# A change to a kernel

A Trainium2 kernel in raw Bass. Each change is traced through the code before it is run; then its result is given, and at the end why.

## The inputs

From the reference program:

~~~python
D_MODEL = 1024
BATCH = 1
SEQ = 512
DEPTH = 1
CHUNK = 64
D_RNN = 1024
RNN_BLOCKS = 16
RNN_BLOCK_DIM = D_RNN // RNN_BLOCKS
CONV_WIDTH = 4
LRU_C = 8.0
N_HEADS = 16
N_KV_HEADS = 4
HEAD_DIM = 64
D_ATTN = N_HEADS * HEAD_DIM
D_KV = N_KV_HEADS * HEAD_DIM
IDX_HEADS = 8
IDX_DIM = 64
TOPK_MAX = 256
D_FF = 4 * D_MODEL
N_BRANCHES = 2
EPS = 1e-6
SPLITS = (D_RNN, D_RNN, D_ATTN, D_KV, D_KV, IDX_HEADS * IDX_DIM, IDX_DIM, IDX_HEADS, N_BRANCHES * D_MODEL)
D_IN = D_RNN + D_RNN + D_ATTN + D_KV + D_KV + IDX_HEADS * IDX_DIM + IDX_DIM + IDX_HEADS + N_BRANCHES * D_MODEL
MEM_LEN = 256
GLA_HEADS = 4
GLA_DK = 64
GLA_DV = 128
GLA_RANK = 16
GLA_TAU = 16.0
GLA_CHUNK = 64
SWA_HEADS = 8
SWA_KV_HEADS = 2
SWA_DH = 64
WINDOW = 128
REL_BUCKETS = 32
REL_MAX_DIST = 128
CROSS_HEADS = 4
CROSS_DH = D_MODEL // CROSS_HEADS
D_FF_2 = 2816
CONV_WIDTH_2 = 3
GLA_KW = GLA_HEADS * GLA_DK
GLA_VW = GLA_HEADS * GLA_DV
SWA_QW = SWA_HEADS * SWA_DH
SWA_KVW = SWA_KV_HEADS * SWA_DH
def setup_inputs(seed=0):
    out = dict(first_inputs(seed))
    for name, value in second_inputs(seed + 1).items():
        if name != "x":
            out[name + "_2"] = value
    return out
def setup_inputs(seed=0):
    import zlib
    import numpy as np
    out = dict(_drawn_inputs(seed))
    spreads = {}
    factors = {'norm1_w': 3.591,
     'rg_ba': 8.0,
     'rg_bx': 8.0,
     'q_norm_w': 8.0,
     'k_norm_w': 8.0,
     'idx_k_norm_w': 6.307,
     'gate_b': 8.0,
     'norm2_w': 2.814,
     'norm_mix_2': 4.761,
     'b_alpha_2': 3.636,
     'gla_gain_2': 8.0,
     'sinks_2': 45.048,
     'norm_cross_2': 8.0,
     'norm_mem_2': 8.0,
     'norm_ffn_2': 15.76,
     'conv_b_2': 32.405,
     'norm_final_2': 8.076}
    for name, (base, spread) in spreads.items():
        noise = np.random.default_rng([zlib.crc32(name.encode()), seed]).standard_normal(out[name].shape)
        drawn = base * np.exp(spread * noise) if base else spread * noise
        out[name] = __import__('jax').numpy.asarray(drawn.astype(out[name].dtype))
    for name, factor in factors.items():
        out[name] = (out[name] * factor).astype(out[name].dtype)
    return out
~~~

## The kernel

This version passes the check below. Parts that the changes do not touch are left out, as marked.

~~~python
from contextlib import ExitStack
import numpy as np
import concourse.bass as bass
from concourse import mybir
F32 = mybir.dt.float32
F32R = mybir.dt.float32r
BF16 = mybir.dt.bfloat16
I32 = mybir.dt.int32
ALU = mybir.AluOpType
ACT = mybir.ActivationFunctionType
AX = mybir.AxisListType.X
ds = bass.ds
P = 128
T = 512
D = 1024
KT = D // P
QT = T // P
MEM = 256
EPS = 1e-6
SLOTS = 4
J_IK = 0
J_IQ = 1
J_K = 5
J_V = 7
J_Q = 9
J_RNN = 17
J_MIX = 33
J_G1 = 49
J_OA = 57
J_OUT = 65
J_FF = 73
J_IN2 = 137
J_OUT2 = 156
J_QC = 164
J_MEM = 172
J_OC = 188
J_FF2 = 196
FF2_GROUPS = (8, 8, 6)
J_END = J_FF2 + 2 * sum(FF2_GROUPS) + 8 * len(FF2_GROUPS)
assert J_END % SLOTS == 0
VEC = {}
NVEC = 0
# ... lines 43 to 48 left out
UNSEEN = -2.0e38
TAKEN = -3.0e38
TOP_K = 128
SEL_ROWS = 32
Y_ATT = 9
MASKED = -1.0e30
GELU_A = 0.7978845608028654
GELU_B = 0.044715
class Steps:
    def __init__(self, eng, sem):
        self.eng, self.sem, self.n, self.more = eng, sem, 0, 0
    def did(self, ins):
        ins.then_inc(self.sem, 1)
        self.n += 1
    def wait(self):
        self.eng.wait_ge(self.sem, self.more + self.n)
    def enter(self, i, per):
        self.more = self.more + i * per
        return self.n
    def leave(self, began, count, per, more):
        assert self.n - began == per, (self.n - began, per)
        self.n, self.more = began + per * count, more
def heads_of_tile(t):
    return (t, 4 + t) if t < 4 else (4 + t, 8 + t)
def build(nc, w_all, x_t, mem_t, vecs, consts, sel_c, rg_w, consts2, row_table, out):
    with ExitStack() as ctx:
        def sb(name, shape, dt=F32):
            return ctx.enter_context(nc.sbuf_tensor(name, shape, dt))
        def sem(name):
            return ctx.enter_context(nc.semaphore(name))
# ... lines 79 to 98 left out
        sq = sb("sq", [P, 2, T])
        acc = sb("acc", [P, T])
        row = acc
        rstd = sb("rstd", [P, T])
        arena = sb("arena", [P, 38, T])
        x = arena[:, 30:38, :]
        def tiles(i, n=1):
            return arena[:, i:i + n, :]
        def flat(ap):
            return ap.rearrange("p a b -> p (a b)")
        p1 = tiles(0, 17)
        score = tiles(17, 3)
        kz = tiles(20, 4)
        vz = tiles(24, 4).rearrange("p g (t c) -> p g t c", c=P)
        keep = flat(tiles(28, 2)).bitcast(BF16).rearrange("p (t c) -> p t c", c=T)
        ikz = tiles(30, 2)
        rel = tiles(32, 2)
        q_raw = tiles(9, 8)
        y_att = tiles(Y_ATT, 8)
        prob = tiles(30, 4)
        prob_t = tiles(34, 4)
        q_now = tiles(17, 2)
        mix = tiles(0, 8)
        gate = arena[:, 19, :]
        sg1 = tiles(20, 8)
        act_t = tiles(0, 2)
        act_s = tiles(2, 2)
        PAD = 8
        rx = [flat(tiles(32, 2))[:, 0:PAD + T], flat(tiles(34, 2))[:, 0:PAD + T]]
        rg = [arena[:, 0, :], arena[:, 1, :]]
        rc = [arena[:, 2, :], arena[:, 3, :]]
# ... lines 130 to 134 left out
        in2 = tiles(0, 19)
        in2_tile = [12] + list(range(12)) + list(range(13, 19))
        c2 = flat(tiles(27, 2))
        w_alpha = c2[:, 0:256]
        rel_rows = c2[:, 256:384]
        bucket = c2[:, 384:768]
        g_qd = tiles(19, 4)
        g_ki = tiles(23, 2)
        g_ke = tiles(25, 2).rearrange("p a b -> p (a b)").rearrange("p (t c) -> p t c", c=256)
        g_bc = tiles(27, 2)
        g_e = arena[:, 29, :]
        g_vt = [arena[:, i, :].rearrange("p (t c) -> p t c", c=P) for i in (27, 28, 29, 0)]
        g_st = flat(tiles(4, 4)).rearrange("p (a n c) -> p a n c", a=2, c=P)
        g_at = [arena[:, i, :] for i in (1, 2, 3, 12)]
        g_o = tiles(23, 4)
        s_kz = tiles(2, 2)
        s_vz = tiles(17, 2).rearrange("p g (t c) -> p g t c", c=P)
        s_bias = flat(tiles(4, 4)).rearrange("p (h c) -> p h c", c=256)
        s_toep = flat(tiles(19, 4)).rearrange("p (h c) -> p h c", c=256)
        s_p = [flat(tiles(i, 2)).rearrange("p (n c) -> p n c", c=256) for i in (19, 21)]
        s_pt = [flat(tiles(i, 2)).rearrange("p (n c) -> p n c", c=P) for i in (27, 0)]
        s_y = tiles(13, 4)
        row_sb = arena[:, 29, :]
        c_q = tiles(0, 8)
        c_k = flat(tiles(8, 4)).rearrange("p (k c) -> p k c", c=MEM)
        c_v = flat(tiles(12, 4)).rearrange("p (e c) -> p e c", c=D)
        c_p = [flat(tiles(i, 2)).rearrange("p (n c) -> p n c", c=MEM) for i in (22, 24)]
        c_pt = [tiles(20, 2), tiles(26, 2)]
        c_vt = flat(tiles(16, 4)).rearrange("p (k c) -> p k c", c=MEM)
        memx = flat(tiles(20, 4)).rearrange("p (k c) -> p k c", c=MEM)
        rstd_m = arena[:, 28, 0:MEM]
# ... lines 166 to 170 left out
        job_ps = [ctx.enter_context(nc.psum_tensor(f"job{i}", [P, T], F32)) for i in range(2)]
        s_ps = [ctx.enter_context(nc.psum_tensor(f"score{i}", [P, T], F32)) for i in range(3)]
        t_ps = [ctx.enter_context(nc.psum_tensor(f"turn{i}", [P, T], F32)) for i in range(2)]
        o_ps = ctx.enter_context(nc.psum_tensor("o", [P, T], F32))
# ... lines 175 to 178 left out
        SEMS = {}
        def s(name):
            if name not in SEMS:
                SEMS[name] = sem(name)
            return SEMS[name]
        def vcol(name, i=0, n=1):
            if isinstance(i, int):
                return vec[:, VEC[name] + i:VEC[name] + i + n]
            return vec[:, ds(i + VEC[name], n)]
        def at(t, i):
            return t[:, i, :] if isinstance(i, int) else flat(t[:, ds(i, 1), :])
        block = ctx.enter_context(nc.Block())
        @block.sync
        def _(sp):
            for sl in range(SLOTS):
                if sl >= 1:
                    sp.wait_ge(x_landed[sl], 16)
                sp.dma_start(raw[:, sl], w_all[sl]).then_inc(raw_landed[sl], 16)
            with sp.Fori(1, J_END // SLOTS) as i:
                for sl in range(SLOTS):
                    sp.wait_ge(s("lo_ready"), i * SLOTS + (sl + 1 - SLOTS))
                    sp.dma_start(raw[:, sl], w_all[ds(i * SLOTS + sl, 1)].rearrange("a p c -> p (a c)")).then_inc(
                        raw_landed[sl], 16)
        @block.gpsimd
        def _(pool):
            nc.gpsimd.memset(rbuf[:], 0.0).then_inc(s("zeroed"), 1)
            with pool.Fori(0, J_END // SLOTS) as i:
                for sl in range(SLOTS):
                    pool.wait_ge(s("hi_ready"), i * SLOTS + (sl + 1))
                    nc.gpsimd.tensor_tensor(w_lo[:, sl], raw[:, sl], w_hi[:, sl].bitcast(F32),
                                            ALU.subtract).then_inc(s("lo_ready"), 1)
# ... lines 210 to 220 left out
        def stat_cols(c):
            return {2: rbuf[:, :, 0:20], 5: rbuf[:, :, 0:8], 7: rbuf[:, 0:2, 0:2]}.get(c, rbuf[:, :, 0:2])
        @block.tensor
        def _(pe):
            mm, tp = nc.tensor.matmul, nc.tensor.transpose
            def block_of(k, kts, hi, lo, n=T, last=7):
                sl, ps = k % SLOTS, job_ps[k % 2]
                for kt in kts:
                    c = slice(kt * P, kt * P + P)
                    mm(ps[:, 0:n], w_hi[:, sl, c], hi[:, kt, 0:n], start=kt == 0, stop=False)
                    mm(ps[:, 0:n], w_hi[:, sl, c], lo[:, kt, 0:n], start=False, stop=False)
                    ins = mm(ps[:, 0:n], w_lo[:, sl, c], hi[:, kt, 0:n], start=False, stop=kt == last)
                return ins
            def open_job(k, m=0):
                pe.wait_ge(s("lo_ready"), 4 * m + (k + 1))
                if not (isinstance(m, int) and k + 4 * m < 2):
                    pe.wait_ge(s("job_taken"), 4 * m + (k - 1))
            def job(k, hi, lo, m=0, n=T, last=7, tiles_ready=None):
                open_job(k, m)
                if tiles_ready is None:
                    block_of(k, range(last + 1), hi, lo, n, last).then_inc(s("job_done"), 1)
                    return
                counts, base = tiles_ready
                for kt in range(last + 1):
                    pe.wait_ge(counts, base + kt + 1)
                    ins = block_of(k, [kt], hi, lo, n, last)
                ins.then_inc(s("job_done"), 1)
            def sum_stat(src, col, rhs):
                for t in range(QT):
                    ins = mm(sums[:, t, col:col + 2], src[:, t * P:t * P + P], rhs, start=True, stop=True)
                return ins
            def turn_stat(c):
                pe.wait_ge(s("st_inv"), c + 1)
                for t in range(QT):
                    ins = tp(s_ps[2][:, t * P:t * P + P], rbuf[:, t, :], ident)
                ins.then_inc(s("st_turn"), 1)
            def spread(t, ps):
                return mm(ps, sel[:, t, :], row[0:SEL_ROWS, :], start=True, stop=True)
            def norm_stat(c, n):
                pe.wait_ge(s("acc_done"), 8 * n + 8)
                sum_stat(acc, 0, ones2).then_inc(s("st_sum"), 1)
            def norm_spread(c, k=None, hi=None, lo=None, n=T):
                if k is not None:
                    open_job(k)
                    block_of(k, range(0, 4), hi, lo, n)
                turn_stat(c)
                if k is not None:
                    block_of(k, range(4, 6), hi, lo, n)
                pe.wait_ge(s("st_row"), c + 1)
                spread(0, t_ps[0][:]).then_inc(s("norm_spread"), 1)
                if k is not None:
                    block_of(k, range(6, 8), hi, lo, n).then_inc(s("job_done"), 1)
# ... lines 273 to 281 left out
            for t in range(QT):
                ins = tp(t_ps[1][:, t * P:t * P + P], p1[:, 0, t * P:t * P + P], ident)
            ins.then_inc(s("iw_turned"), 1)
            pe.wait_ge(s("st_row"), 2)
            pe.wait_ge(s("rstd_ready"), 1)
            spread(0, t_ps[0][:]).then_inc(s("qk_spread"), 1)
            job(J_IQ + 3, a_hi, a_lo)
            job(J_K, a_hi, a_lo)
            job(J_K + 1, a_hi, a_lo)
            pe.wait_ge(s("ik_landed"), 16)
            pe.wait_ge(s("job_taken"), 5)
            for n in range(24):
                t, h = 1 + n // 8, n % 8
                if n >= 3:
                    pe.wait_ge(s("idx_relu"), n - 2)
                mm(s_ps[n % 3][:, 0:P * (t + 1)], p1[:, J_IQ + h // 2, t * P:t * P + P],
                   ikz[:, h % 2, 0:P * (t + 1)], start=True, stop=True).then_inc(s("idx_mm"), 1)
            job(J_V, a_hi, a_lo)
            job(J_V + 1, a_hi, a_lo)
            pe.wait_ge(s("qk_sq"), 2)
            sum_stat(sq[:, 1], 0, halves).then_inc(s("qk_sum"), 1)
            with pe.Fori(0, 2) as i:
                for k in range(4):
                    job(J_Q + k, a_hi, a_lo, m=i)
                    pe.wait_ge(s("qk_sq"), 4 * i + (k + 3))
                    for t in range(QT):
                        ins = mm(o_ps[:, ds(i * 8 + (t * 32 + 2 * k + 2), 2)], sq[:, k % 2, t * P:t * P + P],
                                 halves, start=True, stop=True)
                    ins.then_inc(s("qk_sum"), 1)
            turn_v = [t_ps[0], t_ps[1]]
            pe.wait_ge(s("iw_ready"), 1)
            for c in range(2):
# ... lines 314 to 323 left out
            for n in range(10):
                if n >= 4:
                    pe.wait_ge(s("qk_normed"), n - 3)
                spread(n, (t_ps + s_ps)[n % 4][:]).then_inc(s("qk_spread"), 1)
            def rnn_gates(u, i):
                pe.wait_ge(s("conv_done"), i * 2 + (u + 1))
                pe.wait_ge(s("rgw_landed"), (i + 1) * 16)
                for c in range(2):
                    ins = mm(rnn_ps[u][c][:], rgw[:, u, c * P:c * P + P], rc[u], start=True, stop=True)
                ins.then_inc(s("rnn_mm"), 1)
            def rnn_body(i, ahead):
                job(J_RNN + 2, a_hi, a_lo, m=i)
                job(J_RNN + 3, a_hi, a_lo, m=i)
                rnn_gates(0, i)
                if ahead:
                    job(J_RNN + 4, a_hi, a_lo, m=i)
                    rnn_gates(1, i)
                    job(J_RNN + 5, a_hi, a_lo, m=i)
# ... lines 342 to 345 left out
            def head(kvt, i, hh):
# ... lines 347 to 350 left out
                def scores(qt, ps):
                    w = P * (qt + 1)
                    mm(ps[:, 0:w], identb[:], keep[:, qt, 0:w], start=True, stop=False)
                    mm(ps[:, 0:w], q_now[:, u, qt * P:qt * P + P], kz[:, 2 * kvt + half, 0:w],
                       start=False, stop=True).then_inc(s("att_mm"), 1)
                if half == 0:
                    pe.wait_ge(s("q_copied"), i * 2 + (kvt * 4 + u + 1))
# ... lines 358 to 399 left out
            def jobs8(k, hi, lo, m=0, tiles_ready=None, n=T, last=7):
                with pe.Fori(0, 2) as i:
                    for c in range(4):
                        job(k + c, hi, lo, m=i + m, n=n, last=last, tiles_ready=tiles_ready if c == 0 else None)
# ... lines 404 to 420 left out
            def in2_jobs(first, n):
                for k in range(J_IN2 + first, J_IN2 + first + n):
                    job(k, b_hi, b_lo)
# ... lines 424 to 427 left out
            pe.wait_ge(s("c2_landed"), 16)
            pe.wait_ge(s("job_taken"), J_IN2 + 1)
            mm(s_ps[2][:, 0:384], rel_rows, bucket, start=True, stop=True).then_inc(s("rel_mm"), 1)
            for c in range(2):
                ins = mm(s_ps[c][:], w_alpha[:, c * P:c * P + P], in2[:, 12, :], start=True, stop=True)
            ins.then_inc(s("gla_z"), 1)
            in2_jobs(3, 7)
            pe.wait_ge(s("job_taken"), J_IN2 + 9)
            for h in range(4):
                if h == 2:
# ... lines 438 to 450 left out
            def gla_products(h):
                for t in range(QT):
                    c = slice(t * P, t * P + P)
                    ins = mm((s_ps + s_ps)[h][:, c], g_ki[:, h // 2, c], g_qd[:, h, c], start=True, stop=True)
                ins.then_inc(s("gla_att"), 1)
# ... lines 456 to 473 left out
            for h in range(4):
# ... lines 475 to 478 left out
                if h >= 2:
                    pe.wait_ge(s("go_ready"), h - 1)
                for t in range(QT):
                    c = slice(t * P, t * P + P)
# ... lines 483 to 489 left out
            for h in range(4):
                pe.wait_ge(s("go_sq"), h + 1)
                if h == 0:
                    pe.wait_ge(s("go_ready"), 4)
                ins = sum_stat(sq[:, h % 2], 2 * h, ones2)
                ins.then_inc(s("st_sum") if h == 3 else s("go_sum"), 1)
            pe.wait_ge(s("job_taken"), J_OUT2)
            for t in range(QT):
                ins = tp(t_ps[0][:, t * P:t * P + P], in2[:, 18, t * P:t * P + P], ident)
            ins.then_inc(s("sv_turned"), 1)
            def bias_band(c):
                mm(t_ps[(c + 1) % 2][:], flip, s_toep[:, 2 * c:2 * c + 2, :], start=True, stop=True).then_inc(
                    s("bias_mm"), 1)
            def go_spread(h):
                spread(h, job_ps[h % 2][:]).then_inc(s("go_spread"), 1)
            pe.wait_ge(s("toep_landed"), 16)
            bias_band(0)
            turn_stat(5)
            pe.wait_ge(s("swa_values"), 1)
            bias_band(1)
            for c in (2, 3):
                pe.wait_ge(s("bias_ready"), c - 1)
                bias_band(c)
            banks = ((s_ps[0], s_ps[1]), (s_ps[2], o_ps))
            def swa_scores(n):
                t, half = n // 2, n % 2
                if n >= 2:
                    pe.wait_ge(s("swa_s"), n - 1)
                for b in range(QT):
                    k0 = max(b - 1, 0) * P
                    c0 = b % 2 * 256 + (P if b == 0 else 0)
                    ins = mm(banks[n % 2][b // 2][:, c0:b % 2 * 256 + 256], in2[:, 13 + t, b * P:b * P + P],
                             s_kz[:, half, k0:(b + 1) * P], start=True, stop=True)
                ins.then_inc(s("swa_mm"), 1)
            pe.wait_ge(s("swa_keys"), 1)
            swa_scores(0)
            pe.wait_ge(s("st_row"), 6)
            go_spread(0)
            go_spread(1)
            swa_scores(1)
            for h in (2, 3):
                pe.wait_ge(s("go_normed"), h - 1)
                go_spread(h)
            for n in range(8):
                t, half = n // 2, n % 2
                pe.wait_ge(s("swa_prob"), n + 1)
                if n >= 1:
                    pe.wait_ge(s("swa_pt"), 2 * n)
                for c in range(2):
                    for b in (2 * c, 2 * c + 1):
                        for e in range(2):
                            if b == 0 and e == 0:
                                continue
                            ins = tp(t_ps[c][:, (b % 2 * 2 + e) * P:(b % 2 * 2 + e + 1) * P],
                                     s_p[n % 2][:, b, e * P:e * P + P], ident)
                    ins.then_inc(s("swa_turn"), 1)
                if n < 6:
                    swa_scores(n + 2)
                pe.wait_ge(s("swa_pt"), 2 * n + 2)
                if n == 0:
                    pe.wait_ge(s("go_normed"), 4)
                if half == 0 and t >= 2:
                    pe.wait_ge(s("swa_out"), t - 1)
                for b in range(QT):
                    for e in range(2):
                        if b == 0 and e == 0:
                            continue
                        ins = mm(job_ps[t % 2][:, b * P:b * P + P], s_vz[:, half, b - 1 + e, :],
                                 s_pt[n % 2][:, 2 * b + e, :], start=half == 0 and b == 0,
                                 stop=half == 1 and b == 3 and e == 1, skip_group_check=True)
                ins.then_inc(s("swa_pv"), 1)
            pe.wait_ge(s("swa_out"), 4)
            jobs8(J_OUT2, a_hi, a_lo, tiles_ready=(s("y2lo_ready"), 0))
# ... lines 563 to 579 left out
            def cross_scores(c):
                if c >= 2:
                    pe.wait_ge(s("cr_exp"), 4 * (c - 1))
                for q in range(QT):
                    for e in range(2):
                        ins = mm(banks[c % 2][q // 2][:, q % 2 * 256:q % 2 * 256 + 256],
                                 c_q[:, 2 * c + e, q * P:q * P + P], c_k[:, 2 * c + e, :],
                                 start=e == 0, stop=e == 1)
                ins.then_inc(s("cr_mm"), 1)
# ... lines 589 to 648 left out
        def _(act):
            fn = nc.scalar.activation
            def split(k, m=0):
                sl = k % SLOTS
                act.wait_ge(raw_landed[sl], 16 * m + 16 * (k // SLOTS + 1))
                if not (isinstance(m, int) and k + 4 * m < SLOTS):
                    act.wait_ge(s("job_done"), 4 * m + (k - 3))
                fn(w_hi[:, sl], raw[:, sl], ACT.Copy).then_inc(s("hi_ready"), 1)
            def root(c):
                act.wait_ge(s("st_ms"), c + 1)
                fn(stat_cols(c), stat_cols(c), ACT.Sqrt).then_inc(s("st_root"), 1)
            def rows(c):
                act.wait_ge(s("st_turn"), c + 1)
                fn(row[:], s_ps[2][:], ACT.Copy).then_inc(s("st_row"), 1)
            def take_rstd(n, dst=None, w=T):
                act.wait_ge(s("norm_spread"), n)
                fn(rstd[:] if dst is None else dst, t_ps[0][:, 0:w], ACT.Copy).then_inc(s("rstd_ready"), 1)
            def square_tile(n, f, src):
                if 8 * n + f >= 2:
                    act.wait_ge(s("acc_done"), max(8 * n + f - 1, 1))
                fn(sq[:, f % 2, :], src, ACT.Square).then_inc(s("sq_ready"), 1)
            def prep(n, f, name, hi):
                square_tile(n, f, x[:, f, :])
                fn(hi[:, f, :], x[:, f, :], ACT.Copy, scale=vcol(name, f)).then_inc(s("xhi_ready"), 1)
            def load_x():
                for c in range(4):
                    act.dma_start(x[:, 2 * c:2 * c + 2, :],
                                  x_t[2 * c:2 * c + 2].rearrange("k p t -> p k t")).then_inc(x_landed[c], 16)
# ... lines 677 to 680 left out
            act.wait_ge(s("vec_landed"), 16)
            fn(small[:, 0:8], vcol("lam", 0, 8), ACT.Abs).then_inc(s("lam_step"), 1)
            act.wait_ge(s("lam_step"), 1)
            fn(small[:, 0:8], small[:, 0:8], ACT.Exp, scale=-1.0).then_inc(s("lam_step"), 1)
            act.wait_ge(s("lam_step"), 2)
            fn(small[:, 0:8], small[:, 0:8], ACT.Ln, bias=1.0).then_inc(s("lam_step"), 1)
            for f in range(8):
                act.wait_ge(x_landed[f // 2], 16)
                fn(a_hi[:, f, :], x[:, f, :], ACT.Copy, scale=vcol("norm1", f)).then_inc(s("xhi_ready"), 1)
                if f == 0:
                    split(0)
# ... lines 692 to 696 left out
            split(4)
            rows(0)
            take_rstd(1)
            split(5)
            act.wait_ge(s("job_taken"), 1)
            act.wait_ge(s("acc_done"), 8)
            fn(sq[:, 0, :], p1[:, 0, :], ACT.Square).then_inc(s("qk_sq"), 1)
            split(6)
            root(1)
            rows(1)
            act.wait_ge(s("iw_turned"), 1)
            fn(iw, t_ps[1][:].rearrange("p (t c) -> p t c", c=P)[:, :, 64:72], ACT.Copy,
               scale=float((64 ** -0.5) * (8 ** -0.5))).then_inc(s("iw_ready"), 1)
            split(7)
            act.wait_ge(s("ik_normed"), 1)
            act.dma_start(ikz[64:128, 1, :], ikz[0:64, 0, :]).then_inc(s("ik_landed"), 16)
            split(8)
            split(9)
            for n in range(24):
                t = 1 + n // 8
                act.wait_ge(s("idx_mm"), n + 1)
                if n >= 2:
                    act.wait_ge(s("idx_acc"), n - 1)
                fn(rel[:, n % 2, 0:P * (t + 1)], s_ps[n % 3][:, 0:P * (t + 1)], ACT.Relu).then_inc(s("idx_relu"), 1)
                if n == 12:
                    act.wait_ge(s("job_taken"), J_K + 1)
                    fn(sq[:, 1, :], p1[:, J_K, :], ACT.Square).then_inc(s("qk_sq"), 1)
            split(10)
            act.wait_ge(s("job_taken"), J_K + 2)
            fn(sq[:, 0, :], p1[:, J_K + 1, :], ACT.Square).then_inc(s("qk_sq"), 1)
            split(11)
            with act.Fori(0, 2) as i:
                for c in range(4):
                    split(J_Q + 3 + c, i)
                    act.wait_ge(s("job_taken"), i * 4 + (J_Q + c + 1))
                    act.wait_ge(s("qk_sum"), i * 4 + (c + 1))
                    fn(sq[:, (c + 1) % 2, :], at(p1, i * 4 + (J_Q + c)), ACT.Square).then_inc(s("qk_sq"), 1)
            act.wait_ge(s("kv_zeroed"), 2)
            for c in range(2):
# ... lines 736 to 743 left out
            def conv_head(u, i):
                act.wait_ge(s("job_taken"), i * 4 + (J_RNN + 2 * u + 1))
                f = i * 2 + u
                fn(rc[u], rx[u][:, PAD:PAD + T], ACT.Identity, scale=vcol("conv_w", f + 24),
                   bias=vcol("conv_b", f)).then_inc(s("conv_head"), 1)
            def gelu_square(u, i):
                act.wait_ge(s("job_taken"), i * 4 + (J_RNN + 2 * u + 2))
                fn(sq[:, u, :], rg[u], ACT.Square).then_inc(s("gelu_sq"), 1)
            def rnn_decay(u, i):
                f, n = i * 2 + u, i * 2 + (u + 1)
                act.wait_ge(s("rnn_mm"), n)
                fn(rr[u], rnn_ps[u][0][:], ACT.Tanh, scale=0.5, bias=half_ba_at(f)).then_inc(s("act_step"), 1)
                fn(ri[u], rnn_ps[u][1][:], ACT.Tanh, scale=0.5, bias=half_bx_at(f)).then_inc(s("rnn_tanh"), 1)
                act.wait_ge(s("rnn_tanh"), n)
                fn(ra[u], rr[u], ACT.Exp, scale=half_lam_at(f), bias=half_lam_at(f)).then_inc(s("act_step"), 1)
                fn(rr[u], rr[u], ACT.Tanh, scale=neg_half_lam_at(f), bias=neg_half_lam_at(f)).then_inc(
                    s("rnn_a"), 1)
            def scol(c0, f):
                return small[:, ds(f + c0, 1)]
            def half_lam_at(f):
                return scol(16, f)
            def neg_half_lam_at(f):
                return scol(24, f)
            def half_ba_at(f):
                return scol(32, f)
            def half_bx_at(f):
                return scol(40, f)
# ... lines 771 to 794 left out
            def q_copy(tile):
                for u in range(2):
                    fn(q_now[:, u, :], at(q_raw, tile + u), ACT.Copy).then_inc(s("q_copied"), 1)
# ... lines 798 to 803 left out
            def two_pairs(kvt, i):
                for hh in range(4):
# ... lines 806 to 824 left out
                    else:
                        act.wait_ge(s("att_pv"), i * 4 + (n + 2))
                        fn(at(arena, f + Y_ATT), o_ps[:], ACT.Copy).then_inc(s("att_out"), 1)
            with act.Fori(0, 2) as i:
                two_pairs(0, i)
# ... lines 830 to 852 left out
            def ff_hidden(c, g, i):
                n = g * 8 + i * 4 + (c + 1)
                act.wait_ge(s("job_taken"), g * 16 + i * 4 + (J_FF + c + 1))
                fn(act_s[:, c % 2, :], act_t[:, c % 2, :], ACT.Square).then_inc(s("ff_sq"), 1)
                fn(at(a_hi, i * 4 + c), act_t[:, c % 2, :], ACT.Square).then_inc(s("fhi_ready"), 1)
# ... lines 858 to 956 left out
            def bias_copy(c):
                act.wait_ge(s("bias_mm"), c + 1)
                fn(s_bias[:, 2 * c:2 * c + 2, :], t_ps[(c + 1) % 2][:].rearrange("p (h c) -> p h c", c=256),
                   ACT.Copy).then_inc(s("bias_ready"), 1)
# ... lines 961 to 969 left out
            def swa_exp(n):
                t, half = n // 2, n % 2
                head = t + 4 * half
                act.wait_ge(s("swa_max"), n + 1)
                fn(w_snk[half], w_max[half], ACT.Exp, bias=vcol("sinks", head)).then_inc(s("swa_exp"), 1)
                for b in range(QT):
                    fn(s_p[half][:, b, :], s_p[half][:, b, :], ACT.Exp, bias=w_max[half][:, b:b + 1],
                       accum_out=w_sum[half][:, b:b + 1]).then_inc(s("swa_exp"), 1)
            def swa_probabilities(n):
                half = n % 2
                act.wait_ge(s("swa_inv"), n + 1)
                for b in range(QT):
                    ins = fn(s_p[half][:, b, :], s_p[half][:, b, :], ACT.Copy, scale=w_inv[half][:, b:b + 1])
                ins.then_inc(s("swa_prob"), 1)
# ... lines 984 to 1018 left out
            for f in range(8):
# ... lines 1020 to 1023 left out
                fn(sq[:, f % 2, 0:MEM], memx[:, f, :], ACT.Square).then_inc(s("memsq"), 1)
                fn(a_hi[:, f, 0:MEM], memx[:, f, :], ACT.Copy, scale=vcol("mem", f)).then_inc(s("memhi"), 1)
            split(J_MEM + 3)
            root(7)
# ... lines 1028 to 1036 left out
            def cross_exp(c):
                act.wait_ge(s("cr_max"), c + 1)
                for q in range(QT):
                    fn(c_p[c % 2][:, q, :], bank2[c % 2][q // 2][:, q % 2 * 256:q % 2 * 256 + 256], ACT.Exp,
                       bias=w_max[c % 2][:, q:q + 1], scale=1 / 16,
                       accum_out=w_sum[c % 2][:, q:q + 1]).then_inc(s("cr_exp"), 1)
            def cross_probabilities(c):
                act.wait_ge(s("cr_inv"), c + 1)
                for q in range(QT):
                    ins = fn(c_p[c % 2][:, q, :], c_p[c % 2][:, q, :], ACT.Copy, scale=w_inv[c % 2][:, q:q + 1])
                ins.then_inc(s("cr_prob"), 1)
# ... lines 1048 to 1069 left out
            def ff2_pair(p, job0, i, f, m):
                for u in range(2):
                    act.wait_ge(s("job_taken"), i * 4 + (job0 + u + 1))
                    col = i * 2 + (22 * u + p)
                    fn(f_c[u], f_u[u][:, PAD:PAD + T], ACT.Identity, scale=vcol("conv_w2", col + 88),
                       bias=vcol("conv_b2", col)).then_inc(s("f_head"), 1)
                act.wait_ge(s("f_conv"), i * 4 + (2 * m + 1))
                fn(f_s, f_c[0], ACT.Silu).then_inc(s("f_silu"), 1)
                act.wait_ge(s("f_prod"), i * 2 + (m + 1))
                fn(at(a_hi, i * 2 + f), f_h, ACT.Copy).then_inc(s("hhi_ready"), 1)
# ... lines 1080 to 1116 left out
        def _(dve):
            v = nc.vector
            st = Steps(dve, s("dve_step"))
            did, settle = st.did, st.wait
            def stt(out_, a, sc, b, op0=ALU.mult, op1=ALU.mult):
                return v.scalar_tensor_tensor(out=out_, in0=a, scalar=sc, in1=b, op0=op0, op1=op1)
            def tt(out_, a, b, op):
                return v.tensor_tensor(out_, a, b, op)
            def ts(out_, a, s1, s2=None, op0=ALU.mult, op1=ALU.bypass):
                if s2 is None:
                    return v.tensor_scalar(out_, a, s1, None, op0)
                return v.tensor_scalar(out_, a, s1, s2, op0, op1)
            def done(k, m=0):
                dve.wait_ge(s("job_done"), 4 * m + (k + 1))
            def take(k, dst, m=0, w=T, by=None):
                done(k, m)
                tt(dst, job_ps[k % 2][:, 0:w], rstd[:] if by is None else by, ALU.mult).then_inc(s("job_taken"), 1)
            def inverse(c, parts):
                dve.wait_ge(s("st_sum"), c + 1)
                for n, (dst, src, a, b) in enumerate(parts):
                    ins = ts(dst, src, a, b, ALU.mult, ALU.add)
                    if n < len(parts) - 1:
                        did(ins)
                ins.then_inc(s("st_ms"), 1)
                dve.wait_ge(s("st_root"), c + 1)
                v.reciprocal(stat_cols(c), stat_cols(c)).then_inc(s("st_inv"), 1)
            def norm_inverse(c):
                inverse(c, [(rbuf[:, :, 0:2], sums[:, :, 0:2], 1.0 / D, EPS)])
            def add_square(n, f):
                dve.wait_ge(s("sq_ready"), 8 * n + f + 1)
                if f == 0:
                    v.tensor_copy(acc[:], sq[:, 0, :]).then_inc(s("acc_done"), 1)
                else:
                    dve.wait_ge(s("acc_done"), 8 * n + f)
                    tt(acc[:], acc[:], sq[:, f % 2, :], ALU.add).then_inc(s("acc_done"), 1)
            def prep(n, f, name, hi, lo):
                add_square(n, f)
                lo_part(n, f, name, hi, lo)
            def lo_part(n, f, name, hi, lo):
                dve.wait_ge(s("xhi_ready"), 8 * n + f + 1)
                stt(lo[:, f, :], x[:, f, :], vcol(name, f), hi[:, f, :].bitcast(F32), ALU.mult,
                    ALU.subtract).then_inc(s("xlo_ready"), 1)
# ... lines 1159 to 1163 left out
                add_square(0, f)
            dve.wait_ge(s("const_landed"), 32)
            v.tensor_copy(identb[:], ident).then_inc(s("identb_ready"), 1)
            did(ts(small[:, 8:16], vcol("lam", 0, 8), -1.0, 0.0, ALU.mult, ALU.max))
            dve.wait_ge(s("lam_step"), 3)
            settle()
            did(tt(small[:, 8:16], small[:, 8:16], small[:, 0:8], ALU.add))
            settle()
            did(ts(half_lam, small[:, 8:16], -4.0))
            did(ts(neg_half_lam, small[:, 8:16], 4.0))
            did(ts(half_ba, vcol("ba", 0, 8), 0.5))
            did(ts(half_bx, vcol("bx", 0, 8), 0.5))
            ts(half_gb, vcol("gate_b", 0, 16), 0.5).then_inc(s("params_ready"), 1)
            v.memset(kz, 0.0).then_inc(s("kv_zeroed"), 1)
            v.memset(vz, 0.0).then_inc(s("kv_zeroed"), 1)
            did(v.memset(ikz, 0.0))
            dve.wait_ge(s("zeroed"), 1)
            norm_inverse(0)
            dve.wait_ge(s("rstd_ready"), 1)
            take(J_IK, p1[:, 0, :])
            take(J_IQ, p1[:, 1, :])
            take(J_IQ + 1, p1[:, 2, :])
            inverse(1, [(rbuf[:, :, 0:2], sums[:, :, 0:2], 1.0 / 64, EPS)])
            take(J_IQ + 2, p1[:, 3, :])
            dve.wait_ge(s("qk_spread"), 1)
            dve.wait_ge(s("job_taken"), 1)
            settle()
            stt(ikz[0:64, 0, :], p1[0:64, 0, :], vcol("ikn")[0:64], t_ps[0][0:64, :]).then_inc(s("ik_normed"), 1)
            for k in (J_IQ + 3, J_K, J_K + 1):
                take(k, p1[:, k, :])
            dve.wait_ge(s("iw_ready"), 1)
            for n in range(24):
                t, h = 1 + n // 8, n % 8
                w = P * (t + 1)
                dve.wait_ge(s("idx_relu"), n + 1)
                if h == 0:
                    ts(score[:, t - 1, 0:w], rel[:, n % 2, 0:w], iw[:, t, h:h + 1]).then_inc(s("idx_acc"), 1)
                else:
                    dve.wait_ge(s("idx_acc"), n)
                    stt(score[:, t - 1, 0:w], rel[:, n % 2, 0:w], iw[:, t, h:h + 1], score[:, t - 1, 0:w],
                        ALU.mult, ALU.add).then_inc(s("idx_acc"), 1)
            dve.wait_ge(s("idx_acc"), 24)
            for t in (1, 2, 3):
# ... lines 1207 to 1232 left out
            for n in range(10):
# ... lines 1234 to 1239 left out
                else:
                    q = p1[:, J_Q + n - 2, :]
                    stt(q, q, vcol("qn"), ps[:]).then_inc(s("qk_normed"), 1)
            def conv_tail(u, i):
                for j in range(3):
                    dve.wait_ge(s("conv_head"), i * 2 + (u + 1)) if j == 0 else settle()
                    ins = stt(rc[u], rx[u][:, PAD - 3 + j:PAD - 3 + j + T], vcol("conv_w", i * 2 + (u + 8 * j)),
                              rc[u], ALU.mult, ALU.add)
                    if j < 2:
                        did(ins)
                ins.then_inc(s("conv_done"), 1)
            def rnn_pair(i, ahead):
# ... lines 1252 to 1265 left out
                for u in range(2):
# ... lines 1267 to 1269 left out
                    settle()
                    stt(rt[u], rt[u], 1.0, rr[u], ALU.add, ALU.mult).then_inc(s("rnn_m"), 1)
                    dve.wait_ge(s("conv_done"), n)
                    did(stt(ri[u], ri[u], 1.0, rc[u], ALU.add, ALU.mult))
# ... lines 1274 to 1278 left out
                for u in range(2):
# ... lines 1280 to 1284 left out
                    settle()
                    stt(rt[u], sq[:, u, :], 0.5, rr[u]).then_inc(s("rnn_y"), 1)
                for u in range(2):
                    n = i * 2 + (u + 1)
# ... lines 1289 to 1303 left out
            for kvt in range(2):
                with dve.Fori(0, 2) as i:
                    began = st.enter(i, 20)
                    for hh in range(4):
                        n, half, f = kvt * 8 + hh, hh % 2, i * 2 + (kvt * 4 + hh // 2)
                        order = (3, 1, 0, 2)
                        def row_max(e):
                            qt = order[e]
                            w, ps = P * (qt + 1), (s_ps[2], s_ps[1], s_ps[2], s_ps[0])[qt]
                            dve.wait_ge(s("att_mm"), i * 16 + (4 * n + e + 1))
                            v.tensor_reduce(nmax[:, qt:qt + 1], ps[:, 0:w], AX, ALU.max,
                                            negate=True).then_inc(s("att_max"), 1)
                        def probabilities(e):
                            qt = order[e]
                            w = P * (qt + 1)
                            dve.wait_ge(s("att_exp"), i * 16 + (4 * n + e + 1))
                            did(v.reciprocal(rinv[:, qt:qt + 1], rsum[:, qt:qt + 1]))
                            settle()
                            ts(prob[:, qt, 0:w], prob[:, qt, 0:w], rinv[:, qt:qt + 1]).then_inc(s("att_prob"), 1)
# ... lines 1323 to 1349 left out
            with dve.Fori(0, 2) as i:
                began = st.enter(i, 0)
                for c in range(4):
# ... lines 1353 to 1355 left out
                    dve.wait_ge(s("sg_ready"), n)
                    stt(at(sg1, f), at(sg1, f), 1.0, job_ps[(J_OA + c) % 2][:], ALU.add, ALU.mult).then_inc(
                        s("job_taken"), 1)
                    dve.wait_ge(s("job_taken"), i * 4 + (J_OA + c + 1))
# ... lines 1360 to 1364 left out
            def add_to_x(k, f):
                done(k)
                tt(x[:, f, :], x[:, f, :], job_ps[k % 2][:], ALU.add).then_inc(s("job_taken"), 1)
                dve.wait_ge(s("job_taken"), k + 1)
# ... lines 1369 to 1372 left out
            def ff_hidden(c, g, i):
                n = g * 8 + i * 4 + (c + 1)
                k, m = J_FF + c, g * 4 + i
                done(k, m)
                if not (isinstance(g, int) and g == 0 and i == 0 and c < 2):
                    dve.wait_ge(s("fhi_ready"), g * 8 + i * 4 + (c - 1))
                stt(act_t[:, c % 2, :], job_ps[k % 2][:], 0.0, rstd[:], ALU.max, ALU.mult).then_inc(
                    s("job_taken"), 1)
                dve.wait_ge(s("fhi_ready"), n)
                tt(at(a_lo, i * 4 + c), act_s[:, c % 2, :], at(a_hi, i * 4 + c).bitcast(F32),
                   ALU.subtract).then_inc(s("flo_ready"), 1)
            def ff_down(c, g, i):
                done(J_FF + 8 + c, g * 4 + i)
                xf = at(x, i * 4 + c)
                tt(xf, xf, job_ps[(J_FF + c) % 2][:], ALU.add).then_inc(s("job_taken"), 1)
# ... lines 1388 to 1409 left out
            def take_in2(first, n=1):
                for k in range(first, first + n):
                    take(J_IN2 + k, in2[:, in2_tile[k], :])
# ... lines 1413 to 1415 left out
            for c in range(2):
                ts(g_bc[:, c, :], s_ps[c][:], vcol("b_alpha", c), 0.0, ALU.add, ALU.min).then_inc(
                    s("z_min"), 1)
            take_in2(3)
# ... lines 1420 to 1440 left out
            for c in range(2):
                take_in2(6 + c)
                dve.wait_ge(s("gla_exp"), 3 * c + 1) if c == 0 else dve.wait_ge(s("gk_end"), 1)
                bc8 = g_bc[:, c, :].rearrange("p (n c) -> p n c", c=64)
                tt(sq[:, 1, :].rearrange("p (n c) -> p n c", c=64),
# ... lines 1446 to 1460 left out
            for h in range(4):
# ... lines 1462 to 1464 left out
                v.copy_predicated(g_at[h].rearrange("p (t c) -> p t c", c=P),
                                  in_chunk.bitcast(I32).unsqueeze(1).to_broadcast([P, QT, P]),
                                  (s_ps + s_ps)[h][:].rearrange("p (t c) -> p t c", c=P)).then_inc(
                    s("at_ready"), 1)
            dve.wait_ge(s("gla_dec"), 1)
# ... lines 1470 to 1473 left out
                    settle()
                if n in (2, 4, 6):
                    take_in2(12 + n // 2)
                for h in range(4):
                    r = slice(64 * (h % 2), 64 * (h % 2) + 64)
                    new, add = g_st[r, h // 2, n + 1, :], t_ps[n % 2][r, h * P:h * P + P]
                    if n == 0:
                        ins = v.tensor_copy(new, add)
                    else:
                        ins = stt(new, g_st[r, h // 2, n, :], g_dec[r, h // 2, n:n + 1], add, ALU.mult, ALU.add)
                    if h < 3:
                        did(ins)
                ins.then_inc(s("state_taken"), 1)
            take_in2(16, 3)
            dve.wait_ge(s("go_ready"), 4)
            did(v.memset(s_kz, 0.0))
            settle()
            did(v.tensor_copy(s_kz[0:64, 0, :], in2[0:64, 17, :]))
            v.tensor_copy(s_kz[64:128, 1, :], in2[64:128, 17, :]).then_inc(s("swa_keys"), 1)
            inverse(5, [(rbuf[:, :, 0:8], sums[:, :, 0:8], 1.0 / P, EPS)])
            dve.wait_ge(s("sv_turned"), 1)
            dve.wait_ge(s("swa_keys"), 1)
            v.memset(s_vz, 0.0).then_inc(s("swa_zero"), 1)
            def go_norm(h):
                dve.wait_ge(s("go_spread"), h + 1)
                did(stt(g_o[:, h, :], g_o[:, h, :], vcol("gla"), job_ps[h % 2][:]))
                dve.wait_ge(s("gr_silu"), h + 1)
                settle()
                tt(g_o[:, h, :], g_o[:, h, :], in2[:, 8 + h, :], ALU.mult).then_inc(s("go_normed"), 1)
            dve.wait_ge(s("bias_ready"), 4)
            for u in range(2):
                did(v.memset(s_p[u][:, 0, 0:P], MASKED))
            banks = ((s_ps[0], s_ps[1]), (s_ps[2], o_ps))
            def swa_max(n):
                t, half = n // 2, n % 2
                head, pp, bank = t + 4 * half, s_p[half], banks[half]
                dve.wait_ge(s("swa_mm"), n + 1)
                if n >= 2:
                    dve.wait_ge(s("swa_turn"), 2 * (n - 1))
# ... lines 1513 to 1516 left out
                stt(pp[:, 2:4, :], bank[1][:].rearrange("p (b c) -> p b c", c=256), 0.125,
                    bias.unsqueeze(1).to_broadcast([P, 2, 256]), ALU.mult, ALU.add).then_inc(s("swa_s"), 1)
                settle()
                dve.wait_ge(s("swa_s"), n + 1)
                did(v.tensor_reduce(w_max[half], pp, AX, ALU.max))
                settle()
                ts(w_max[half], w_max[half], vcol("sinks", head), -1.0, ALU.max, ALU.mult).then_inc(
                    s("swa_max"), 1)
            def swa_inverse(n):
                half = n % 2
                dve.wait_ge(s("swa_exp"), 5 * n + 5)
                did(tt(w_inv[half], w_sum[half], w_snk[half], ALU.add))
                settle()
                v.reciprocal(w_inv[half], w_inv[half]).then_inc(s("swa_inv"), 1)
# ... lines 1531 to 1567 left out
            def cross_max(c):
                dve.wait_ge(s("cr_mm"), c + 1)
                for b in range(2):
                    did(v.tensor_reduce(w_max[c % 2][:, 2 * b:2 * b + 2],
                                        banks[c % 2][b][:].rearrange("p (q c) -> p q c", c=MEM), AX, ALU.max))
                settle()
                ts(w_max[c % 2], w_max[c % 2], -1.0 / 16).then_inc(s("cr_max"), 1)
            def cross_inverse(c):
                dve.wait_ge(s("cr_exp"), 4 * c + 4)
                v.reciprocal(w_inv[c % 2], w_sum[c % 2]).then_inc(s("cr_inv"), 1)
# ... lines 1578 to 1596 left out
            def ff2_pair(p, job0, i, f, m):
                for u in range(2):
                    take(job0 + u, f_u[u][:, PAD:PAD + T], m=i)
                    dve.wait_ge(s("job_taken"), i * 4 + (job0 + u + 1))
                    for j in range(2):
                        dve.wait_ge(s("f_head"), i * 4 + (2 * m + u + 1)) if j == 0 else settle()
                        ins = stt(f_c[u], f_u[u][:, PAD - 2 + j:PAD - 2 + j + T],
                                  vcol("conv_w2", i * 2 + (44 * j + 22 * u + p)), f_c[u], ALU.mult, ALU.add)
# ... lines 1605 to 1639 left out
            for f in range(8):
                stt(o_out[:, f, :], x[:, f, :], vcol("final", f), rstd[:]).then_inc(s("out_ready"), 1)
def pack(w, cols=None):
    k, c = w.shape
    if c % P:
        w = np.concatenate([w, np.zeros((k, P - c % P), w.dtype)], axis=1)
    return w.reshape(k // P, P, -1, P).transpose(2, 1, 0, 3).reshape(-1, P, k)
def columns(a):
    return a.reshape(-1, P).T
def interleave(a, b):
    return np.stack([a, b], axis=1).reshape((-1,) + a.shape[1:])
# ... lines 1651 to 1726 left out
def kernel(**inputs):
    import concourse.bacc as bacc
    from concourse.bass_utils import run_bass_kernel_spmd
    nc = bacc.Bacc("TRN2", target_bir_lowering=False, num_devices=1)
    arrays = {k: np.ascontiguousarray(v) for k, v in layout({k: np.asarray(v) for k, v in inputs.items()}).items()}
    args = {k: nc.dram_tensor(k, v.shape, F32, kind="ExternalInput").ap() for k, v in arrays.items()}
    row_table = nc.dram_tensor("row_table", (8, 384), F32, kind="Internal").ap()
    out = nc.dram_tensor("out_t", (KT, P, T), F32, kind="ExternalOutput").ap()
    build(nc, row_table=row_table, out=out, **args)
    r = run_bass_kernel_spmd(nc, [arrays], core_ids=[0])
    y = np.asarray(r.results[0]["out_t"])
    return np.ascontiguousarray(y.reshape(D, T).T)[None]
~~~

## The check

Each version is built for the chip and then run in the instruction-level simulator with its race detector on. The run must end, and the outputs must be finite and agree with the reference within bounds. A version can fail by a data race, a semaphore race, a deadlock, NaN or inf, wrong values, a read of memory that it has not written, or a refusal by the build. The simulator fills memory that was never written with NaN and refuses most reads of bytes that still belong to an earlier tile.

## Change 1, to the kernel above

~~~diff
--- before.py
+++ after.py
@@ -111,7 +111,7 @@
         kz = tiles(20, 4)
         vz = tiles(24, 4).rearrange("p g (t c) -> p g t c", c=P)
         keep = flat(tiles(28, 2)).bitcast(BF16).rearrange("p (t c) -> p t c", c=T)
-        ikz = tiles(30, 2)
+        ik_rows = arena[:, 30, :]
         rel = tiles(32, 2)
         q_raw = tiles(9, 8)
         y_att = tiles(Y_ATT, 8)
@@ -147,7 +147,6 @@
         g_st = flat(tiles(4, 4)).rearrange("p (a n c) -> p a n c", a=2, c=P)
         g_at = [arena[:, i, :] for i in (1, 2, 3, 12)]
         g_o = tiles(23, 4)
-        s_kz = tiles(2, 2)
         s_vz = tiles(17, 2).rearrange("p g (t c) -> p g t c", c=P)
         s_bias = flat(tiles(4, 4)).rearrange("p (h c) -> p h c", c=256)
         s_toep = flat(tiles(19, 4)).rearrange("p (h c) -> p h c", c=256)
@@ -294,8 +293,9 @@
                 t, h = 1 + n // 8, n % 8
                 if n >= 3:
                     pe.wait_ge(s("idx_relu"), n - 2)
-                mm(s_ps[n % 3][:, 0:P * (t + 1)], p1[:, J_IQ + h // 2, t * P:t * P + P],
-                   ikz[:, h % 2, 0:P * (t + 1)], start=True, stop=True).then_inc(s("idx_mm"), 1)
+                r = slice(64 * (h % 2), 64 * (h % 2) + 64)
+                mm(s_ps[n % 3][:, 0:P * (t + 1)], p1[r, J_IQ + h // 2, t * P:t * P + P],
+                   ik_rows[r, 0:P * (t + 1)], start=True, stop=True).then_inc(s("idx_mm"), 1)
             job(J_V, a_hi, a_lo)
             job(J_V + 1, a_hi, a_lo)
             pe.wait_ge(s("qk_sq"), 2)
@@ -511,22 +511,27 @@
                 pe.wait_ge(s("bias_ready"), c - 1)
                 bias_band(c)
             banks = ((s_ps[0], s_ps[1]), (s_ps[2], o_ps))
-            def swa_scores(n):
+            def swa_block(n, b):
                 t, half = n // 2, n % 2
-                if n >= 2:
-                    pe.wait_ge(s("swa_s"), n - 1)
+                r = slice(64 * half, 64 * half + 64)
+                k0 = max(b - 1, 0) * P
+                c0 = b % 2 * 256 + (P if b == 0 else 0)
+                return mm(banks[half][b // 2][:, c0:b % 2 * 256 + 256], in2[r, 13 + t, b * P:b * P + P],
+                          in2[r, 17, k0:(b + 1) * P], start=True, stop=True)
+            def swa_scores(t):
+                if t >= 1:
+                    pe.wait_ge(s("swa_s"), 2 * t)
                 for b in range(QT):
-                    k0 = max(b - 1, 0) * P
-                    c0 = b % 2 * 256 + (P if b == 0 else 0)
-                    ins = mm(banks[n % 2][b // 2][:, c0:b % 2 * 256 + 256], in2[:, 13 + t, b * P:b * P + P],
-                             s_kz[:, half, k0:(b + 1) * P], start=True, stop=True)
+                    ins = swa_block(2 * t, b)
+                    if b == QT - 1:
+                        ins.then_inc(s("swa_mm"), 1)
+                    ins = swa_block(2 * t + 1, b)
                 ins.then_inc(s("swa_mm"), 1)
-            pe.wait_ge(s("swa_keys"), 1)
+            pe.wait_ge(s("go_ready"), 4)
             swa_scores(0)
             pe.wait_ge(s("st_row"), 6)
             go_spread(0)
             go_spread(1)
-            swa_scores(1)
             for h in (2, 3):
                 pe.wait_ge(s("go_normed"), h - 1)
                 go_spread(h)
@@ -543,8 +548,8 @@
                             ins = tp(t_ps[c][:, (b % 2 * 2 + e) * P:(b % 2 * 2 + e + 1) * P],
                                      s_p[n % 2][:, b, e * P:e * P + P], ident)
                     ins.then_inc(s("swa_turn"), 1)
-                if n < 6:
-                    swa_scores(n + 2)
+                if half == 1 and n < 6:
+                    swa_scores(t + 1)
                 pe.wait_ge(s("swa_pt"), 2 * n + 2)
                 if n == 0:
                     pe.wait_ge(s("go_normed"), 4)
@@ -709,7 +714,7 @@
                scale=float((64 ** -0.5) * (8 ** -0.5))).then_inc(s("iw_ready"), 1)
             split(7)
             act.wait_ge(s("ik_normed"), 1)
-            act.dma_start(ikz[64:128, 1, :], ikz[0:64, 0, :]).then_inc(s("ik_landed"), 16)
+            act.dma_start(ik_rows[64:128, :], ik_rows[0:64, :]).then_inc(s("ik_landed"), 16)
             split(8)
             split(9)
             for n in range(24):
@@ -1176,7 +1181,6 @@
             ts(half_gb, vcol("gate_b", 0, 16), 0.5).then_inc(s("params_ready"), 1)
             v.memset(kz, 0.0).then_inc(s("kv_zeroed"), 1)
             v.memset(vz, 0.0).then_inc(s("kv_zeroed"), 1)
-            did(v.memset(ikz, 0.0))
             dve.wait_ge(s("zeroed"), 1)
             norm_inverse(0)
             dve.wait_ge(s("rstd_ready"), 1)
@@ -1188,7 +1192,7 @@
             dve.wait_ge(s("qk_spread"), 1)
             dve.wait_ge(s("job_taken"), 1)
             settle()
-            stt(ikz[0:64, 0, :], p1[0:64, 0, :], vcol("ikn")[0:64], t_ps[0][0:64, :]).then_inc(s("ik_normed"), 1)
+            stt(ik_rows[0:64, :], p1[0:64, 0, :], vcol("ikn")[0:64], t_ps[0][0:64, :]).then_inc(s("ik_normed"), 1)
             for k in (J_IQ + 3, J_K, J_K + 1):
                 take(k, p1[:, k, :])
             dve.wait_ge(s("iw_ready"), 1)
@@ -1486,13 +1490,9 @@
                 ins.then_inc(s("state_taken"), 1)
             take_in2(16, 3)
             dve.wait_ge(s("go_ready"), 4)
-            did(v.memset(s_kz, 0.0))
-            settle()
-            did(v.tensor_copy(s_kz[0:64, 0, :], in2[0:64, 17, :]))
-            v.tensor_copy(s_kz[64:128, 1, :], in2[64:128, 17, :]).then_inc(s("swa_keys"), 1)
             inverse(5, [(rbuf[:, :, 0:8], sums[:, :, 0:8], 1.0 / P, EPS)])
             dve.wait_ge(s("sv_turned"), 1)
-            dve.wait_ge(s("swa_keys"), 1)
+            dve.wait_ge(s("swa_mm"), 8)
             v.memset(s_vz, 0.0).then_inc(s("swa_zero"), 1)
             def go_norm(h):
                 dve.wait_ge(s("go_spread"), h + 1)
~~~

### Trace

1. The hunks, in order.
- Views: `ikz = tiles(30, 2)` becomes `ik_rows = arena[:, 30, :]`, one tile. `s_kz = tiles(2, 2)` goes.
- PE index scores: operands are cut to 64 partitions, `p1[r, ...]` and `ik_rows[r, ...]`. Output banks are `s_ps[n % 3]`, semaphores `idx_relu` and `idx_mm`.
- PE window scores: `swa_scores(t)` now issues both halves of tile t, reads `in2[r, 17, ...]`, waits `swa_s` at 2t, and increments `swa_mm` twice. The wait on `swa_keys` becomes `go_ready` at 4, and `swa_scores(1)` before the loop goes.
- PE loop: the next scores are issued only at odd n below 6.
- ACT: the DMA copies `ik_rows[0:64, :]` to `ik_rows[64:128, :]`.
- DVE: the memset of `ikz` goes, and `stt` writes `ik_rows[0:64, :]`.
- DVE: the memset of `s_kz`, a `settle()`, the two copies and the `swa_keys` wait go. A wait `swa_mm` at 8 is put before `v.memset(s_vz, 0.0)`.

2. Who writes `ik_rows` before its first read? Partitions 0 to 63 come from the `stt` that increments `ik_normed`. ACT waits `ik_normed` at 1 before the DMA, which writes partitions 64 to 127 and adds 16 to `ik_landed`. PE has `pe.wait_ge(s("ik_landed"), 16)` before n = 0. For n = 0 at t = 1, r is 0:64 and columns are 0:256. For n = 1, r is 64:128. For n = 23, t = 3, r is 64:128 and columns are 0:512. All of these bytes are written. A full 16 on a DMA semaphore means that the data has landed, as the Trainium skill's DMA page says. The removed zeros are not missed, because the halves are no longer multiplied through 128 rows.

3. Does the `stt` overwrite x tile 0, which is arena tile 30, too early? It waits `qk_spread` at 1. PE issues that spread after `rstd_ready` and after index jobs that consumed `a_hi` and `a_lo`, both made from x. Its own `take` of p1 tile 0 is covered by `job_taken` at 1. The old memset wrote the same tile earlier than this write, so the removal only takes an early writer away. `settle()` uses the Python count, which falls by one together with the removed `did`. This part closes.

4. Do the two row tiles collide in PSUM? Even h uses rows 0 to 63 and odd h rows 64 to 127. The Trainium skill's PSUM page says that different row tiles must not write one bank and quadrant at once. Consecutive index products use banks n % 3, so n = 0, 1, 2 are in three banks. n = 3 reuses bank 0 only after `idx_relu` reaches 1, which ACT gives after reading n = 0. In the middle, n = 12 waits for 10, which covers n = 9. The last, n = 23, waits for 21, which covers n = 20. This closes.

5. The window scores use `banks[half]`: half 0 goes to `s_ps[0]` and `s_ps[1]`, half 1 to `s_ps[2]` and `o_ps`. The two row tiles never share a bank. For b = 0, c0 is 128 and k0 is 0, so 128 columns match 128 keys. For b = 3, c0 is 256 and k0 is 256, so 256 columns match keys 256 to 511. The operands of each product start on the same partition, 0 or 64. Shapes close.

6. Are the keys in `in2[:, 17, :]` written before PE reads them? DVE runs `take_in2(16, 3)`, which takes jobs J_IN2 + 16 to J_IN2 + 18 into tiles 16, 17 and 18. PE waits `job_taken` at J_OUT2, which is 156, equal to 137 + 19. That covers all three tiles before `swa_scores(0)`.

7. What else touches tile 17? `s_vz = tiles(17, 2)` covers tiles 17 and 18. The keys are now read in place, so the memset of `s_vz` would erase them. The new line `dve.wait_ge(s("swa_mm"), 8)` guards exactly that. The question is whether 8 can be reached at that point.

8. Count `swa_mm`. `swa_scores(t)` adds 2: one on `if b == QT - 1:` for half 0, one after the loop for half 1. t = 0 gives 2, t = 1 gives 4, t = 2 gives 6 and t = 3 gives 8. So DVE must see all four calls finished.

9. What do the later calls wait for? `if t >= 1: pe.wait_ge(s("swa_s"), 2 * t)` asks for 2, 4 and 6. The increment of `swa_s` is in DVE's `swa_max(n)`, on the `stt` that reads `bank[1]`. `swa_max` is defined after the memset in the DVE program, so its calls stand behind the wait for 8. ScalarE and VectorE run their queues in order, and a wait stops the DVE program there. With `swa_s` at 0, `swa_scores(1)` cannot start. Some lines of `swa_max` are left out, but none can run before its definition.

10. Are there further links? `swa_scores(1)` is called at n = 1 of the PE loop, behind `swa_prob` at 1 and 2. ACT's `swa_probabilities` waits `swa_inv`, which DVE's `swa_inverse` increments, and ACT's `swa_exp` waits `swa_max`. Both DVE helpers come after the blocked wait. At most `swa_mm` is 2.

11. Even 2 may be too high. PE has `pe.wait_ge(s("swa_values"), 1)` after `turn_stat(5)` and before `swa_scores(0)`. The increment of `swa_values` is in left-out lines, so its tie to `swa_zero` is not settled here. The finding does not need it: with `swa_values` met, `swa_mm` stops at 2, and without it at 0. Both are under 8.

12. Could something release DVE before this place? `inverse(5, ...)` needs `st_sum` and `st_root`; PE gives `st_sum` at h = 3 and ACT gives the root after `st_ms`. `sv_turned` is given by PE before the bias bands. So DVE reaches the new wait on every schedule. The removed waits on `swa_keys` leave no unmatched waiter in the printed lines, since PE now waits `go_ready` at 4.

13. Weighing: the indexer half of the change closes on ordering, operands and banks. The window half holds a certain cycle: DVE waits for eight score increments, PE needs `swa_s` from DVE for the third onward. No schedule avoids it, and no earlier race or bad value was found. The forecast is that the run stops with DVE at `swa_mm` 8 and PE stuck at `swa_values` or at `swa_prob` in its loop.

Verdict before the run: it deadlocks (chance of passing: 2 in 100).

### Result

The version deadlocked.

~~~text
DeadlockException: Deadlock detected!
simulate(): machine quiescent with 60 timeline(s) still parked — deadlock:
  core 0 I-10064: parked on SemWait { wait: SyncWait { sync_type: semaphore, id: 173, ant_name: Some("swa_mm"), wait_mode: sem_ge_imm, wait_value: Some(8), wait_reg: None }, receive_overhead_ns: 7 }
  core 0 I-11177: parked on SemWait { wait: SyncWait { sync_type: semaphore, id: 108, ant_name: Some("lo_ready"), wait_mode: sem_ge_reg, wait_value: None, wait_reg: Some("SP_tmp_64") }, receive_overhead_ns: 0 }
  core 0 I-129: parked on SemWait { wait: SyncWait { sync_type: semaphore, id: 110, ant_name: Some("hi_ready"), wait_mode: sem_ge_reg, wait_value: None, wait_reg: Some("Pool_tmp_126") }, receive_overhead_ns: 35 }
[cut]
~~~

## Trying a fix

Steps 7 to 10 found it: I-10064 is DVE at `swa_mm` 8. The repair must part `s_vz` from the keys; freed tiles 2 and 3 do. Also, paired scores overwrite `s_ps[2]` before `st_row` 6, and calls at odd n likely starve an earlier `swa_max(n + 2)`.

~~~diff
--- before.py
+++ after.py
@@ -148,5 +148,5 @@
         g_at = [arena[:, i, :] for i in (1, 2, 3, 12)]
         g_o = tiles(23, 4)
-        s_vz = tiles(17, 2).rearrange("p g (t c) -> p g t c", c=P)
+        s_vz = tiles(2, 2).rearrange("p g (t c) -> p g t c", c=P)
         s_bias = flat(tiles(4, 4)).rearrange("p (h c) -> p h c", c=256)
         s_toep = flat(tiles(19, 4)).rearrange("p (h c) -> p h c", c=256)
@@ -529,6 +529,6 @@
                 ins.then_inc(s("swa_mm"), 1)
             pe.wait_ge(s("go_ready"), 4)
+            pe.wait_ge(s("st_row"), 6)
             swa_scores(0)
-            pe.wait_ge(s("st_row"), 6)
             go_spread(0)
             go_spread(1)
@@ -549,5 +549,5 @@
                                      s_p[n % 2][:, b, e * P:e * P + P], ident)
                     ins.then_inc(s("swa_turn"), 1)
-                if half == 1 and n < 6:
+                if half == 0 and n < 6:
                     swa_scores(t + 1)
                 pe.wait_ge(s("swa_pt"), 2 * n + 2)
@@ -1493,5 +1493,4 @@
             inverse(5, [(rbuf[:, :, 0:8], sums[:, :, 0:8], 1.0 / P, EPS)])
             dve.wait_ge(s("sv_turned"), 1)
-            dve.wait_ge(s("swa_mm"), 8)
             v.memset(s_vz, 0.0).then_inc(s("swa_zero"), 1)
             def go_norm(h):
~~~

Tile 17 keeps the keys, so the memset needs no score count; `go_ready` 4 already guarded tiles 2 and 3 for `s_kz`. `st_row` 6 now protects `s_ps[2]`. Even n supplies each score no later in the PE loop than the first kernel did. The risks are a left-out `rows(5)` standing behind `swa_exp(0)`, and an unseen writer of tiles 2 and 3 before the last value product. Both look unlikely. Chance of passing: 85 in 100.

The patched version passed the check.

The run confirms the patched version, which was not run on a chip. Moving `s_vz` to tiles 2 and 3 cures the cycle and keeps the paired products. The `st_row` and `half == 0` hunks were not tested alone. They rest on guesses at left-out lines: "overwrite `s_ps[2]`" is unproven, since in-order ScalarE may finish `rows(5)` before `bias_ready` 2.

## Why change 1 failed

The rule comes from the code: an in-order engine must not wait for increments that need its own later instructions. Before the change, VectorE copied the keys into `s_kz`, in tiles 2 and 3, and the memset of `s_vz` stood behind the waits on `sv_turned` and `swa_keys`. It needed no score product, so no circle existed. A chip would hang on the failing version too (not run).

The trace in hindsight. The forecast was right. Steps 8 and 9 decided it. Step 13 is false in "or at `swa_prob` in its loop": before that loop PE meets `pe.wait_ge(s("go_normed"), h - 1)`, value 1 for h = 2, and `go_norm` is behind the blocked wait. PE stops there at the latest. The message does not print PE's wait, so whether `swa_values` held PE first stays open; step 11 left that to lines not printed.

To carry over. When a wait is added to an in-order engine, for instance before a buffer is overwritten, count the increments that the wait needs and check whether the later ones depend on instructions behind it on the same engine.
